# Later parameter and constant loads in a two-layer trunk, a small extra TensorE matmul before the rotary projections, and a reworked softmax normalisation with changed attention pacing

A Trainium2 kernel in Tile, reviewed for correctness before it was run.

## The reference

~~~python
import jax, jax.numpy as jnp
from jax import lax
import numpy as np
D_MODEL = 1024
BATCH = 1
SEQ = 256
DEPTH = 2
CONV_WIDTH = D_MODEL
CONV_K = 3
ATTN_GROUPS = ((128, 1), (512, 4), (2048, 16))
HEADS_PER_GROUP = 8
HEAD_DIM = 64
ATTN_BLK = 128
ATTN_OUT = HEADS_PER_GROUP * HEAD_DIM
ROPE_THETA = 10000.0
GMLP_WIDTH = D_MODEL
GMLP_GROUPS = 8
GMLP_GROUP_DIM = GMLP_WIDTH // GMLP_GROUPS
GMLP_CHUNK = 128
D_FF = ((-(-8 * D_MODEL // 3)) + 255) // 256 * 256
ALPHA = (2 * DEPTH) ** 0.25
BETA = (8 * DEPTH) ** -0.25
LN_EPS = 1e-5
GROUP_COL = HEADS_PER_GROUP * HEAD_DIM
SPLIT_SIZES = ([D_MODEL] * 3 + [CONV_WIDTH] * 3 + [GROUP_COL] * (3 * len(ATTN_GROUPS)) + [GMLP_WIDTH] * 2)
N_IN = sum(SPLIT_SIZES)
kernel_name = 'hybrid_conv_dilattn_gmlp_deepnorm'
def layer_norm(x, g, b):
    x32 = x.astype(jnp.float32)
    mu = jnp.mean(x32, axis=-1, keepdims=True)
    var = jnp.mean(jnp.square(x32 - mu), axis=-1, keepdims=True)
    y = (x32 - mu) * lax.rsqrt(var + LN_EPS) * g.astype(jnp.float32) + b.astype(jnp.float32)
    return y.astype(x.dtype)
def rope(t, positions):
    half = HEAD_DIM // 2
    inv_freq = ROPE_THETA ** (-jnp.arange(half, dtype=jnp.float32) / half)
    ang = positions.astype(jnp.float32)[..., None] * inv_freq
    cos = jnp.cos(ang)[:, :, None, :]
    sin = jnp.sin(ang)[:, :, None, :]
    t32 = t.astype(jnp.float32)
    t1, t2 = t32[..., :half], t32[..., half:]
    return jnp.concatenate([t1 * cos - t2 * sin, t2 * cos + t1 * sin], axis=-1).astype(t.dtype)
def short_conv_mixer(b_gate, c_gate, h, conv_w):
    z = c_gate * h
    conv = lax.conv_general_dilated(
        z, conv_w[:, None, :].astype(z.dtype), window_strides=(1,), padding=[(CONV_K - 1, 0)],
        dimension_numbers=('NWC', 'WIO', 'NWC'), feature_group_count=CONV_WIDTH)
    return b_gate * conv
def dilated_window_attention(q, k, v, window, dil):
    B, S, H, Dh = q.shape
    steps = window // dil
    span = dil * ATTN_BLK
    s_pad = -(-S // span) * span
    L = s_pad // dil
    nb = L // ATTN_BLK
    pad = ((0, 0), (0, s_pad - S), (0, 0), (0, 0))
    def fold(a):
        a = jnp.pad(a, pad).reshape(B, L, dil, H, Dh).transpose(0, 2, 1, 3, 4)
        return a.reshape(B, dil, nb, ATTN_BLK, H, Dh)
    qb, kb, vb = fold(q), fold(k), fold(v)
    blk_pad = ((0, 0), (0, 0), (1, 0), (0, 0), (0, 0), (0, 0))
    kw = jnp.concatenate([jnp.pad(kb, blk_pad)[:, :, :-1], kb], axis=3)
    vw = jnp.concatenate([jnp.pad(vb, blk_pad)[:, :, :-1], vb], axis=3)
    s = jnp.einsum('brnqhd,brnkhd->brnhqk', qb, kw).astype(jnp.float32) * (HEAD_DIM ** -0.5)
    qi = jnp.arange(ATTN_BLK)[:, None] + ATTN_BLK
    ki = jnp.arange(2 * ATTN_BLK)[None, :]
    dist = qi - ki
    band = (dist >= 0) & (dist <= steps)
    first = (jnp.arange(nb)[:, None, None] == 0) & (ki[None] < ATTN_BLK)
    valid = band[None] & jnp.logical_not(first)
    s = jnp.where(valid[None, None, :, None], s, -jnp.inf)
    lse = jax.nn.logsumexp(s, axis=-1)
    p = jnp.exp(s - lse[..., None]).astype(v.dtype)
    o = jnp.einsum('brnhqk,brnkhd->brnqhd', p, vw)
    o = o.reshape(B, dil, L, H, Dh).transpose(0, 2, 1, 3, 4).reshape(B, s_pad, H, Dh)[:, :S]
    lse = lse.transpose(0, 1, 2, 4, 3).reshape(B, dil, L, H).transpose(0, 2, 1, 3).reshape(B, s_pad, H)[:, :S]
    return o, lse
def dilated_attention_mixer(qkv_parts, positions):
    B, S, _ = qkv_parts[0].shape
    outs, lses = [], []
    for g, (window, dil) in enumerate(ATTN_GROUPS):
        q = rope(qkv_parts[3 * g].reshape(B, S, HEADS_PER_GROUP, HEAD_DIM), positions)
        k = rope(qkv_parts[3 * g + 1].reshape(B, S, HEADS_PER_GROUP, HEAD_DIM), positions)
        v = qkv_parts[3 * g + 2].reshape(B, S, HEADS_PER_GROUP, HEAD_DIM)
        o, lse = dilated_window_attention(q, k, v, window, dil)
        outs.append(o)
        lses.append(lse)
    wts = jax.nn.softmax(jnp.stack(lses, axis=0), axis=0)
    o = sum(wts[g][..., None].astype(outs[g].dtype) * outs[g] for g in range(len(ATTN_GROUPS)))
    return o.reshape(B, S, ATTN_OUT)
def chunked_spatial_gating(u_pre, v_pre, ln_g, ln_b, w_s, b_s):
    B, S, _ = u_pre.shape
    u = jax.nn.gelu(u_pre, approximate=False)
    v = layer_norm(jax.nn.gelu(v_pre, approximate=False), ln_g, ln_b)
    n = S // GMLP_CHUNK
    vc = v.reshape(B, n, GMLP_CHUNK, GMLP_GROUPS, GMLP_GROUP_DIM)
    tril = jnp.tril(jnp.ones((GMLP_CHUNK, GMLP_CHUNK), dtype=w_s.dtype))
    w_causal = w_s * tril[None]
    sp = jnp.einsum('gij,bnjgc->bnigc', w_causal, vc) + b_s.T[None, None, :, :, None]
    return u * sp.reshape(B, S, GMLP_WIDTH)
def setup_inputs(seed: int = 0) -> dict:
    key = jax.random.key(seed)
    ks = jax.random.split(key, 24)
    f32 = jnp.float32
    def nrm(k, shape, fan_in, scale=1.0):
        return jax.random.normal(k, shape, f32) * (scale * fan_in ** -0.5)
    col_scale = np.ones((N_IN,), np.float32)
    off = 3 * D_MODEL + 3 * CONV_WIDTH
    for g in range(len(ATTN_GROUPS)):
        vs = off + (3 * g + 2) * GROUP_COL
        col_scale[vs:vs + GROUP_COL] = BETA
    x = jax.random.normal(ks[0], (BATCH, SEQ, D_MODEL), f32)
    offset = jax.random.randint(ks[1], (BATCH, 1), 0, 4096, dtype=jnp.int32)
    positions = (offset + jnp.arange(SEQ, dtype=jnp.int32)[None, :]).astype(jnp.int32)
    return {
        'x': x,
        'positions': positions,
        'w_in': nrm(ks[2], (DEPTH, D_MODEL, N_IN), D_MODEL) * jnp.asarray(col_scale),
        'conv_w': nrm(ks[3], (DEPTH, CONV_K, CONV_WIDTH), CONV_K),
        'gmlp_ln_g': 1.0 + 0.02 * jax.random.normal(ks[4], (DEPTH, GMLP_WIDTH), f32),
        'gmlp_ln_b': 0.02 * jax.random.normal(ks[5], (DEPTH, GMLP_WIDTH), f32),
        'w_s': nrm(ks[6], (DEPTH, GMLP_GROUPS, GMLP_CHUNK, GMLP_CHUNK), GMLP_CHUNK),
        'b_s': 1.0 + 0.1 * jax.random.normal(ks[7], (DEPTH, GMLP_GROUPS, GMLP_CHUNK), f32),
        'p_a': nrm(ks[8], (DEPTH, CONV_WIDTH, D_MODEL), CONV_WIDTH, BETA),
        'p_b': nrm(ks[9], (DEPTH, ATTN_OUT, D_MODEL), ATTN_OUT, BETA),
        'p_c': nrm(ks[10], (DEPTH, GMLP_WIDTH, D_MODEL), GMLP_WIDTH, BETA),
        'w_o': nrm(ks[11], (DEPTH, D_MODEL, D_MODEL), D_MODEL, BETA),
        'ln1_g': 1.0 + 0.02 * jax.random.normal(ks[12], (DEPTH, D_MODEL), f32),
        'ln1_b': 0.02 * jax.random.normal(ks[13], (DEPTH, D_MODEL), f32),
        'w_gate': nrm(ks[14], (DEPTH, D_MODEL, D_FF), D_MODEL),
        'w_up': nrm(ks[15], (DEPTH, D_MODEL, D_FF), D_MODEL, BETA),
        'w_down': nrm(ks[16], (DEPTH, D_FF, D_MODEL), D_FF, BETA),
        'ln2_g': 1.0 + 0.02 * jax.random.normal(ks[17], (DEPTH, D_MODEL), f32),
        'ln2_b': 0.02 * jax.random.normal(ks[18], (DEPTH, D_MODEL), f32),
    }
def reference(x, positions, w_in, conv_w, gmlp_ln_g, gmlp_ln_b, w_s, b_s, p_a, p_b, p_c, w_o,
              ln1_g, ln1_b, w_gate, w_up, w_down, ln2_g, ln2_b):
    split_points = np.cumsum(np.array(SPLIT_SIZES))[:-1].tolist()
    n_attn = 3 * len(ATTN_GROUPS)
    for l in range(DEPTH):
        proj = x @ w_in[l].astype(x.dtype)
        parts = jnp.split(proj, split_points, axis=-1)
        g_a, g_b, g_c = (jax.nn.sigmoid(p) for p in parts[0:3])
        y_a = short_conv_mixer(parts[3], parts[4], parts[5], conv_w[l])
        y_b = dilated_attention_mixer(parts[6:6 + n_attn], positions)
        y_c = chunked_spatial_gating(parts[6 + n_attn], parts[7 + n_attn], gmlp_ln_g[l], gmlp_ln_b[l],
                                     w_s[l], b_s[l])
        m = g_a * (y_a @ p_a[l]) + g_b * (y_b @ p_b[l]) + g_c * (y_c @ p_c[l])
        x = layer_norm(ALPHA * x + m @ w_o[l], ln1_g[l], ln1_b[l])
        h = jax.nn.silu(x @ w_gate[l]) * (x @ w_up[l])
        x = layer_norm(ALPHA * x + h @ w_down[l], ln2_g[l], ln2_b[l])
    return x
_drawn_inputs = setup_inputs
def setup_inputs(seed=0):
    import zlib
    import numpy as np
    out = dict(_drawn_inputs(seed))
    spreads = {}
    factors = {'gmlp_ln_g': 50.831, 'gmlp_ln_b': 48.495, 'b_s': 6.37, 'p_b': 4.326}
    for name, (base, spread) in spreads.items():
        noise = np.random.default_rng([zlib.crc32(name.encode()), seed]).standard_normal(out[name].shape)
        drawn = base * np.exp(spread * noise) if base else spread * noise
        out[name] = __import__('jax').numpy.asarray(drawn.astype(out[name].dtype))
    for name, factor in factors.items():
        out[name] = (out[name] * factor).astype(out[name].dtype)
    return out
~~~

## The kernel before

This version passed the check below.

~~~python
import math
from collections import deque
from contextlib import ExitStack
import numpy as np
import concourse.bass as bass
import concourse.tile as tile
from concourse import mybir
from concourse._compat import with_exitstack
F32 = mybir.dt.float32
F32R = mybir.dt.float32r
I32 = mybir.dt.int32
AF = mybir.ActivationFunctionType
OP = mybir.AluOpType
D = 1024
S = 256
DEPTH = 2
HD = 64
NH = 8
NG = 3
DIL = (1, 4, 16)
GCOL = NH * HD
DFF = 2816
N_IN = 12800
OFF_GATE = 0
OFF_B = 3 * D
OFF_C = 4 * D
OFF_H = 5 * D
OFF_ATT = 6 * D
OFF_U = OFF_ATT + 9 * GCOL
OFF_V = OFF_U + D
ALPHA = (2 * DEPTH) ** 0.25
EPS = 1e-5
NEG = -1.0e30
MAGIC = 12582912.0
PIECE = 512
RAW = 3
NS = 72
SPARE = 11
TICK = 1300
CALM = 8
LOW = 4
HIGH = 8
TOP = 10
WAIT = 5
PACE = 0.4
C_ID = 0
C_FREQ = 128
C_SGN = C_FREQ + 1
C_TRI = C_SGN + 1
C_M = C_TRI + 128
C_N = C_M + 2 * 512
TWO_PI = 2 * math.pi
PI_PARTS = (6.283203125, -1.7818063497543335e-05, 2.4308402678243113e-10)
PI_REST = -1.7817820655182004e-05
T20 = (0.053710938, -0.00010341406, 3.8022847e-09)
T9 = (0.4873047, 2.6166439e-05, 9.111355e-09)
def constants():
    c = np.zeros((128, C_N), np.float32)
    i = np.arange(128)
    c[:, C_ID:C_ID + 128] = np.eye(128)
    tok = np.arange(S).reshape(128, 2).T.reshape(-1)
    for t in range(2):
        own = slice(t * 128, (t + 1) * 128)
        m = C_M + t * 512
        for g, (keys, n) in enumerate(((slice(0, S), S), (own, 128), (own, 128))):
            dist = tok[own, None] - tok[None, keys]
            ok = (dist >= 0) & (dist % DIL[g] == 0) & (dist <= 128 * DIL[g])
            c[:, m:m + n] = np.where(ok, 0.0, NEG)
            m += n
    c[:, C_TRI:C_TRI + 128] = i[:, None] <= i[None, :]
    c[:, C_FREQ] = (10000.0 ** (-(i % 32) / 32.0)).astype(np.float32)
    c[:, C_SGN] = np.where(i % 64 < 32, -1.0, 1.0)
    return c
@with_exitstack
def trunk(ctx: ExitStack, tc: tile.TileContext, a, out):
    nc = tc.nc
    V = nc.vector
    PS = bass.MemoryType.PSUM
    cp = ctx.enter_context(tc.tile_pool(name="cp", bufs=1))
    wp = ctx.enter_context(tc.tile_pool(name="wp", bufs=RAW))
    sl = ctx.enter_context(tc.tile_pool(name="sl", bufs=NS))
    tp = ctx.enter_context(tc.tile_pool(name="tp", bufs=2))
    pa = ctx.enter_context(tc.tile_pool(name="pa", bufs=4, space=PS))
    pt = ctx.enter_context(tc.tile_pool(name="pt", bufs=4, space=PS))
    ctx.enter_context(tc.manual_schedule())
    live = [0]
    def flat(name, dt=F32):
        live[0] += 1
        assert live[0] <= NS, name
        return sl.tile([128, 512], dt, tag="slot", name=name)
    def slot(name, dt=F32):
        return flat(name, dt).rearrange("p (b s) -> p b s", b=2)
    def free(n=1):
        live[0] -= n
    def small(name, shape, bufs=2):
        return tp.tile(list(shape), F32, tag=name, name=name, bufs=bufs)
    def acc():
        return pa.tile([128, 512], F32, tag="acc", name="acc")
    def trp():
        return pt.tile([128, 512], F32, tag="trp", name="trp")
    con = cp.tile([128, C_N], F32, name="con")
    ident = con[:, C_ID:C_ID + 128]
    xt = cp.tile([128, 2, D], F32, name="xt")
    xh = cp.tile([128, 8, S], F32R, name="xh")
    xl = cp.tile([128, 8, S], F32R, name="xl")
    cos = cp.tile([128, S], F32, name="cos")
    sin = cp.tile([128, S], F32, name="sin")
    eps = cp.tile([128, 1], F32, name="eps")
    half_pi = cp.tile([128, 1], F32, name="half_pi")
    cnt = dict(loaded=0, split=0, made=0, front=0, hold=3, calm=0)
    panels = []
    class Panel:
        def __init__(self, src, kc, nw):
            self.src, self.kc, self.nw = src, kc, nw
            self.n = kc * nw // PIECE
            self.h, self.l = [], []
        def load(self, parts=1, between=lambda: None):
            self.raw = wp.tile([128, 2048], F32, tag="raw", name="raw")
            raw = self.raw[:, :self.kc * self.nw].rearrange("p (k n) -> p k n", k=self.kc)
            src = self.src.rearrange("(k p) n -> p k n", p=128)
            n = self.kc // parts
            for i in range(0, self.kc, n):
                nc.sync.dma_start(raw[:, i:i + n], src[:, i:i + n])
                if i == 0:
                    between()
        def piece(self):
            r = self.raw[:, len(self.h) * PIECE:(len(self.h) + 1) * PIECE]
            h, l = flat("wh", F32R), flat("wl", F32R)
            split(h, l, r)
            self.h.append(h)
            self.l.append(l)
        def at(self, k, c, n):
            i, o = divmod(k * self.nw + c, PIECE)
            while len(self.h) <= i:
                piece()
            cnt["front"] = max(cnt["front"], self.first + i + 1)
            return self.h[i][:, o:o + n], self.l[i][:, o:o + n]
    def split(h, l, src):
        nc.scalar.activation(h, src, AF.Copy)
        V.tensor_tensor(l, src, h.bitcast(F32), op=OP.subtract)
    def load_to(n, *x):
        while cnt["loaded"] < min(n, len(panels)):
            panels[cnt["loaded"]].load(*x)
            cnt["loaded"] += 1
    def piece():
        p = panels[cnt["split"]]
        load_to(cnt["split"] + 1)
        p.piece()
        cnt["made"] += 1
        if len(p.h) == p.n:
            cnt["split"] += 1
            load_to(cnt["split"] + RAW)
    def used(n=1):
        free(2 * n)
    hooks = deque()
    slow = deque()
    timed = []
    clock = [0, 0, 0]
    def soon(n, f):
        timed.append((clock[1] + n, f))
    def tick():
        clock[1] += 1
        loaded = False
        while timed and timed[0][0] <= clock[1]:
            timed.pop(0)[1]()
            loaded = True
        if hooks:
            hooks.popleft()()
        clock[2] += PACE if slow else 0
        if clock[2] >= 1:
            clock[2] -= 1
            slow.popleft()()
            loaded = True
        lead = cnt["made"] - cnt["front"]
        if clock[1] <= cnt["calm"] and lead >= CALM:
            n = 0
        elif lead < LOW:
            n = 2
        elif loaded:
            n = 1 if lead < HIGH else 0
        elif slow:
            n = 2 if lead < TOP else 1
        else:
            n = 1 + (clock[1] % 2 and not hooks)
        for _ in range(n):
            if cnt["made"] != cnt["hold"] and cnt["split"] < len(panels) and live[0] + 2 + SPARE <= NS:
                piece()
    def spend(ns):
        clock[0] += ns
        if clock[0] >= TICK:
            clock[0] -= TICK
            tick()
    def mm3(o, hl, rhs_h, rhs_l, first, last):
        nc.tensor.matmul(o, lhsT=hl[0], rhs=rhs_h, start=first, stop=False)
        nc.tensor.matmul(o, lhsT=hl[0], rhs=rhs_l, start=False, stop=False)
        nc.tensor.matmul(o, lhsT=hl[1], rhs=rhs_h, start=False, stop=last)
    def feat(p, rhs):
        ps = acc()
        for b in range(2):
            for k in range(p.kc):
                mm3(ps[:, b * S:(b + 1) * S], p.at(k, b * 128, 128), *rhs(k), k == 0, k == p.kc - 1)
                if b == 1 and k % 2 == 1:
                    used()
                if b == 0 or k < p.kc - 1:
                    spend(327)
        spend(327)
        return ps.rearrange("p (b s) -> p b s", b=2)
    def toks(ps, lhs, p, k, c, n, first, last):
        h, l = p.at(k, c, n)
        nc.tensor.matmul(ps, lhsT=lhs[0], rhs=h, start=first, stop=False)
        nc.tensor.matmul(ps, lhsT=lhs[0], rhs=l, start=False, stop=False)
        nc.tensor.matmul(ps, lhsT=lhs[1], rhs=h, start=False, stop=last)
        if not last:
            spend(1.28 * n)
    def xf(k):
        return xh[:, k, :], xl[:, k, :]
    def by_residue(x):
        if len(x.shape) == 2:
            return x.rearrange("p (q m) -> p m q", m=2)
        return x.rearrange("p b (q m) -> p b m q", m=2)
    def xres(k, t):
        return by_residue(xh[:, k, :])[:, t], by_residue(xl[:, k, :])[:, t]
    def xtok(k, t):
        c = slice(t * 128, (t + 1) * 128)
        return xh[:, k, c], xl[:, k, c]
    def ytok(y, k, t):
        c = slice(t * 128, (t + 1) * 128)
        return y[k // 2][0][:, k % 2, c], y[k // 2][1][:, k % 2, c]
    def to_features(t, q):
        ps = trp()
        for k in range(4):
            nc.tensor.transpose(ps[:, k * 128:(k + 1) * 128], xt[:, t, (4 * q + k) * 128:(4 * q + k + 1) * 128], ident)
        c = (slice(None), slice(4 * q, 4 * q + 4), slice(t * 128, (t + 1) * 128))
        split(xh[c], xl[c], ps.rearrange("p (k s) -> p k s", k=4))
    def load_gb(g, b, dma=nc.gpsimd.dma_start):
        gb = []
        for v in (g, b):
            for h in range(2):
                s = flat("gb")
                dma(s, v[h * 512:(h + 1) * 512].partition_broadcast(128))
                gb.append(s)
        return gb
    def norm(src, stats, gb, done=lambda h: None):
        mv = small("mv", (128, 2))
        V.bn_aggr(mv, stats.rearrange("p a b -> p (a b)"))
        sd = small("sd", (128, 4))
        mean = mv[:, 0:1]
        nc.scalar.activation(sd[:, 0:1], mv[:, 1:2], AF.Sqrt, bias=eps)
        V.tensor_scalar(sd[:, 3:4], mv[:, 1:2], EPS, None, op0=OP.add)
        V.scalar_tensor_tensor(src[0], src[0], mean, gb[0], op0=OP.subtract, op1=OP.mult)
        V.reciprocal(sd[:, 1:2], sd[:, 0:1])
        V.scalar_tensor_tensor(sd[:, 2:3], sd[:, 1:2], sd[:, 3:4], sd[:, 1:2], op0=OP.mult, op1=OP.mult)
        V.tensor_scalar(sd[:, 3:4], sd[:, 2:3], -0.5, 1.5, op0=OP.mult, op1=OP.add)
        V.tensor_tensor(sd[:, 0:1], sd[:, 3:4], sd[:, 1:2], op=OP.mult)
        V.scalar_tensor_tensor(src[0], src[0], sd[:, 0:1], gb[2], op0=OP.mult, op1=OP.add)
        done(0)
        V.scalar_tensor_tensor(src[1], src[1], mean, gb[1], op0=OP.subtract, op1=OP.mult)
        V.scalar_tensor_tensor(src[1], src[1], sd[:, 0:1], gb[3], op0=OP.mult, op1=OP.add)
        done(1)
    def x_half(t, h):
        return xt[:, t, h * 512:(h + 1) * 512]
    x_st = {}
    def resid(t, h, ps):
        V.scalar_tensor_tensor(x_half(t, h), x_half(t, h), ALPHA, ps, op0=OP.mult, op1=OP.add)
        if h == 0:
            x_st[t] = small("xst", (128, 2, 6))
        V.bn_stats(x_st[t][:, h, :], x_half(t, h))
    rope = {}
    def rope_load():
        hooks.append(lambda: nc.sync.dma_start(con, a["con"]))
        rope["pos"] = flat("pos").bitcast(I32)[:, :S]
        hooks.append(lambda: nc.sync.dma_start(rope["pos"], a["positions"][0].partition_broadcast(128)))
    def rope_tables():
        pos = rope["pos"]
        T = [slot(f"rt{i}") for i in range(3)]
        todo = []
        class Later:
            def __getattr__(self, name):
                return lambda *x, **y: todo.append((getattr(nc.vector, name), x, y))
        V = Later()
        ang, n3, n2, fr, w = [T[i // 2][:, i % 2, :] for i in range(5)]
        def rnd(o, i, s):
            V.tensor_scalar(o, i, s, MAGIC, op0=OP.mult, op1=OP.add)
            V.tensor_scalar(o, o, MAGIC, None, op0=OP.subtract)
        def less(o, n, s):
            V.scalar_tensor_tensor(o, n, -s, o, op0=OP.mult, op1=OP.add)
        V.tensor_copy(ang.rearrange("p (m q) -> p m q", m=2), by_residue(pos))
        V.tensor_scalar(ang, ang, con[:, C_FREQ:C_FREQ + 1], None, op0=OP.mult)
        rnd(n3, ang, 2.0 ** -20)
        less(ang, n3, 2.0 ** 20)
        rnd(n2, ang, 2.0 ** -9)
        less(ang, n2, 2.0 ** 9)
        rnd(w, ang, 1.0 / TWO_PI)
        for s in PI_PARTS:
            less(ang, w, s)
        def turns(o, n, parts):
            V.tensor_scalar(o, n, parts[0], None, op0=OP.mult)
            rnd(w, o, 1.0)
            V.tensor_tensor(o, o, w, op=OP.subtract)
            for s in parts[1:]:
                V.scalar_tensor_tensor(o, n, s, o, op0=OP.mult, op1=OP.add)
        turns(fr, n3, T20)
        turns(sin, n2, T9)
        V.tensor_tensor(fr, fr, sin, op=OP.add)
        rnd(w, fr, 1.0)
        V.tensor_tensor(fr, fr, w, op=OP.subtract)
        V.scalar_tensor_tensor(ang, fr, TWO_PI, ang, op0=OP.mult, op1=OP.add)
        rnd(w, ang, 1.0 / TWO_PI)
        less(ang, w, PI_PARTS[0])
        less(ang, w, PI_REST)
        V.tensor_scalar(ang, ang, 3.1415925, -3.1415925, op0=OP.min, op1=OP.max)
        todo.append((nc.scalar.activation, (sin, ang, AF.Sin), {}))
        V.tensor_scalar(sin, sin, con[:, C_SGN:C_SGN + 1], None, op0=OP.mult)
        V.scalar_tensor_tensor(w, ang, -1.0, ang, op0=OP.mult, op1=OP.min)
        todo.append((nc.scalar.activation, (cos, w, AF.Sin), dict(bias=half_pi)))
        for i in range(0, len(todo), 2):
            def two(i=i):
                for f, x, y in todo[i:i + 2]:
                    f(*x, **y)
            hooks.append(two)
        hooks.append(lambda: free(4))
        for t in range(2):
            hooks.append(lambda t=t: nc.sync.dma_start(xt[:, t, :], a["x"][0, t * 128:(t + 1) * 128, :]))
    def layer(L, steps):
        first, final = L == 0, L == DEPTH - 1
        w_in = a["w_in"][L]
        st = {}
        def win(c, n=256, k=8, k0=0):
            return Panel(w_in[k0 * 128:(k0 + k) * 128, c:c + n], k, n)
        def half(w, kh, nh):
            return Panel(w[kh * 512:(kh + 1) * 512, nh * 512:(nh + 1) * 512], 4, 512)
        def params():
            def dma(*x):
                if first:
                    hooks.append(lambda: nc.sync.dma_start(*x))
                else:
                    nc.gpsimd.dma_start(*x)
            st["gb"] = load_gb(a["gmlp_ln_g"][L], a["gmlp_ln_b"][L], dma)
            ws = [flat(f"ws{q}").rearrange("p (g j) -> p g j", g=4) for q in range(2)]
            for q in range(2):
                dma(ws[q], a["w_s"][L][:, 4 * q:4 * q + 4])
            st["bs"] = [flat(f"bs{q}") for q in range(2)]
            for q in range(2):
                dma(st["bs"][q], a["b_s"][L][4 * q:4 * q + 4].rearrange("g i -> (g i)").partition_broadcast(128))
            st["cw"] = small("cw", (128, 3, 8))
            dma(st["cw"], a["conv_w"][L])
            st["wsT"] = ws
            def spatial(q):
                V.tensor_tensor(ws[q], ws[q], con[:, None, C_TRI:C_TRI + 128].to_broadcast([128, 4, 128]), op=OP.mult)
            st["later"] = [lambda: spatial(0), lambda: spatial(1)]
        def turn_x(t, wait):
            cnt["calm"] = clock[1] + wait + 2
            hooks.extend([lambda: None] * wait + [lambda q=q: to_features(t, q) for q in range(2)])
        v_t = {}
        def gv(P):
            sts = [small("gst", (128, 2, 6)) for t in range(2)]
            def done(t, nh, ps):
                v_t[t, nh] = flat(f"gv{t}{nh}")
                nc.scalar.activation(v_t[t, nh], ps, AF.Gelu)
                V.bn_stats(sts[t][:, nh, :], v_t[t, nh])
                if nh == 1:
                    norm([v_t[t, h] for h in range(2)], sts[t], st["gb"])
                spend(656)
            def part(ps, t, nh, kh):
                for k in range(4 * kh, 4 * kh + 4):
                    toks(ps, xtok(k, t), P[2 * nh + kh], k % 4, 0, 512, k == 0, k == 7)
                    if t:
                        used()
            if first:
                for nh in range(2):
                    ps = [acc(), acc()]
                    for k in range(8):
                        if nh == 0 and k < 6:
                            x_part(k + 2)
                            piece()
                            cnt["hold"] = cnt["made"] if k < 5 else None
                        for t in range(2):
                            toks(ps[t], xtok(k, t), P[2 * nh + k // 4], k % 4, 0, 512, k == 0, k == 7)
                        used()
                    for t in range(2):
                        done(t, nh, ps[t])
            else:
                for t in range(2):
                    for nh in range(2):
                        ps = acc()
                        for kh in range(2):
                            part(ps, t, nh, kh)
                        done(t, nh, ps)
                        if t == nh == 0:
                            turn_x(1, 2)
            free(4)
            if first:
                rope_tables()
            for f in st["later"]:
                hooks.extend([lambda: None] * 3 + [f])
        c = OFF_V
        steps.append(([win(c + nh * 512, 512, 4, k0) for nh in range(2) for k0 in (0, 4)], gv))
        va = {}
        def av(g):
            def f(P):
                ps = [acc(), acc()]
                for k in range(8):
                    for t in range(2):
                        toks(ps[t], xres(k, t), P[k // 4], k % 4, 0, 512, k == 0, k == 7)
                    used()
                for t in range(2):
                    va[g, t] = flat(f"va{g}{t}")
                    nc.scalar.activation(va[g, t], ps[t], AF.Copy)
                    spend(656)
            return f
        for g in range(NG):
            c = OFF_ATT + (3 * g + 2) * GCOL
            steps.append(([win(c, 512, 4, 0), win(c, 512, 4, 4)], av(g)))
        qk = {}
        def stack(hf, w, r):
            up, dn = slice(0, 64), slice(64, 128)
            kh = None
            if w:
                kh = slot("kh", F32R)
                nc.scalar.activation(kh, r, AF.Copy)
            for i, (own, other) in enumerate(((up, dn), (dn, up))):
                s = slot("stack", F32R)
                if w:
                    nc.scalar.activation(s[other], r[own], AF.Copy)
                    V.tensor_tensor(s[own], r[own], kh[own].bitcast(F32), op=OP.subtract)
                else:
                    nc.scalar.activation(s[own], r[own], AF.Copy)
                    V.tensor_tensor(s[other], r[own], s[own].bitcast(F32), op=OP.subtract)
                qk[hf, "s", w, i] = s
            qk[hf, "kh"] = kh
            free()
        def rot(hf, g, w):
            def f(P):
                ps = feat(P[0], xf)
                r, sw = slot(f"qk{hf}{g}{w}"), slot("sw")
                nc.scalar.activation(r.rearrange("p b (m q) -> p b m q", m=2), by_residue(ps), AF.Copy)
                for o, i in ((0, 32), (32, 0), (64, 96), (96, 64)):
                    nc.sync.dma_start(sw[o:o + 32], r[i:i + 32])
                qk[hf, g, w] = r
                def turned():
                    V.tensor_tensor(r, r, cos[:, None, :].to_broadcast([128, 2, S]), op=OP.mult)
                    V.tensor_tensor(sw, sw, sin[:, None, :].to_broadcast([128, 2, S]), op=OP.mult)
                    V.tensor_tensor(r, r, sw, op=OP.add)
                    free()
                    if g == 0:
                        stack(hf, w, r)
                soon(8, turned)
                if w == 1 and g == NG - 1:
                    soon(12, lambda: attend(hf))
            return f
        yb = {}
        def attend(hf):
            state = {}
            def scores(b):
                own = [slice(t * 128, (t + 1) * 128) for t in range(2)]
                rows = [slice(0, 64), slice(64, 128)]
                both = [(t, r) for t in range(2) for r in range(2)]
                ps = {i: trp() for i in both}
                for t, r in both:
                    q, k = qk[hf, "s", 0, r], qk[hf, "s", 1, r]
                    nc.tensor.matmul(ps[t, r][:, :S], lhsT=q[:, b, own[t]], rhs=k[:, b, :], start=True, stop=False)
                for t, r in both:
                    q, k, d = qk[hf, "s", 0, r], qk[hf, "kh"], rows[r]
                    nc.tensor.matmul(ps[t, r][:, :S], lhsT=q[d, b, own[t]], rhs=k[d, b, :], start=False, stop=True)
                for t in range(2):
                    for g in range(1, NG):
                        for r, d in enumerate(rows):
                            q, k = qk[hf, g, 0], qk[hf, g, 1]
                            nc.tensor.matmul(ps[t, r][:, (g + 1) * 128:(g + 2) * 128], lhsT=q[d, b, own[t]], rhs=k[d, b, own[t]], start=True, stop=True)
                for t, r in both:
                    p = flat("p")
                    ml = small("ml", (128, 4), 8)
                    V.tensor_tensor_reduce(p, ps[t, r], con[:, C_M + t * 512:C_M + (t + 1) * 512], -0.125, 3.0e38, OP.add, OP.min, ml[:, 0:1])
                    nc.scalar.activation(p, p, AF.Exp, bias=ml[:, 0:1], scale=-1.0, accum_out=ml[:, 1:2])
                    state["p", b, t, r] = (p, ml)
            def normal(b, t):
                for r in range(2):
                    p, ml = state["p", b, t, r]
                    V.reciprocal(ml[:, 2:3], ml[:, 1:2])
                    V.tensor_scalar(p, p, ml[:, 2:3], None, op0=OP.mult)
            def turn(b, t):
                for r in range(2):
                    p = state["p", b, t, r][0]
                    pT = state["t", b, t, r] = flat("pT")
                    ps = trp()
                    for i in range(4):
                        nc.tensor.transpose(ps[:, i * 128:(i + 1) * 128], p[:, i * 128:(i + 1) * 128], ident)
                    nc.scalar.activation(pT, ps, AF.Copy)
                    free()
            def pv(b):
                o = acc()
                for t in range(2):
                    for i, (g, kt) in enumerate(((0, 0), (0, 1), (1, t), (2, t))):
                        for r in range(2):
                            h = 4 * hf + 2 * b + r
                            nc.tensor.matmul(o[64 * r:64 * r + 64, t * 128:(t + 1) * 128], lhsT=va[g, kt][:, h * 64:(h + 1) * 64],
                                             rhs=state["t", b, t, r][:, i * 128:(i + 1) * 128], start=(i == 0), stop=(i == 3))
                free(4)
                if b == 0:
                    yb[hf] = (slot(f"ybh{hf}", F32R), slot(f"ybl{hf}", F32R))
                split(by_residue(yb[hf][0][:, b, :]), by_residue(yb[hf][1][:, b, :]),
                      o[:, :S].rearrange("p (m q) -> p m q", m=2))
                if b == 1:
                    free(15 if hf else 9)
                    st["attended"] = hf + 1
            def go(*fs):
                slow.append(lambda: [f(*x) for f, *x in fs])
            go((scores, 0))
            go()
            go((normal, 0, 0))
            go((normal, 0, 1))
            go((scores, 1))
            go((turn, 0, 0))
            go((normal, 1, 0), (turn, 0, 1))
            go((normal, 1, 1))
            go((pv, 0))
            go((turn, 1, 0))
            go((turn, 1, 1))
            go()
            go((pv, 1))
        for hf in range(2):
            for g in range(NG):
                for w in range(2):
                    steps.append(([win(OFF_ATT + (3 * g + w) * GCOL + hf * 256)], rot(hf, g, w)))
        ya = {}
        def conv(j, which):
            def f(P):
                ps = feat(P[0], xf)
                cw = st["cw"]
                if which == 0:
                    st["c"] = slot("cc")
                    nc.scalar.activation(st["c"], ps, AF.Copy)
                elif which == 1:
                    z = st["c"]
                    y = st["y"] = slot("cy")
                    V.tensor_tensor(z, z, ps, op=OP.mult)
                    for i in (2, 1, 0):
                        for b in range(2):
                            w, n = cw[:, i, 2 * j + b:2 * j + b + 1], 2 - i
                            if n == 0:
                                V.tensor_scalar(y[:, b, :], z[:, b, :], w, None, op0=OP.mult)
                            else:
                                V.scalar_tensor_tensor(y[:, b, n:], z[:, b, :S - n], w, y[:, b, n:], op0=OP.mult, op1=OP.add)
                    free()
                else:
                    y = st["y"]
                    V.tensor_tensor(y, y, ps, op=OP.mult)
                    ya[j] = (slot(f"yah{j}", F32R), slot(f"yal{j}", F32R))
                    split(ya[j][0], ya[j][1], y)
                    free()
            return f
        for j in range(4):
            for i, c in enumerate((OFF_C, OFF_H, OFF_B)):
                steps.append(([win(c + j * 256)], conv(j, i)))
        yc = {}
        def gu(j):
            def f(P):
                sp = acc()
                for b in range(2):
                    g = 2 * j + b
                    for n in range(2):
                        vv = v_t[n, g // 4][:, (g % 4) * 128:(g % 4 + 1) * 128]
                        nc.tensor.matmul(sp[:, (2 * b + n) * 128:(2 * b + n + 1) * 128], lhsT=vv, rhs=st["wsT"][g // 4][:, g % 4, :], start=True, stop=True)
                s = slot("sp")
                for b in range(2):
                    g = 2 * j + b
                    V.tensor_tensor(s[:, b, :].rearrange("p (n i) -> p n i", n=2),
                                    sp[:, b * 256:(b + 1) * 256].rearrange("p (n i) -> p n i", n=2),
                                    st["bs"][g // 4][:, None, (g % 4) * 128:(g % 4 + 1) * 128].to_broadcast([128, 2, 128]), op=OP.add)
                ps = feat(P[0], xf)
                u = slot("u")
                nc.scalar.activation(u, ps, AF.Gelu)
                V.tensor_tensor(u, u, s, op=OP.mult)
                yc[j] = (slot(f"ych{j}", F32R), slot(f"ycl{j}", F32R))
                split(yc[j][0], yc[j][1], u)
                free(2)
                if j == 3:
                    free(8)
            return f
        for j in range(4):
            steps.append(([win(OFF_U + j * 256)], gu(j)))
        mT = {}
        def gate(j, i):
            def f(P):
                ps = feat(P[0], xf)
                s = st["g", i] = slot(f"sg{i}")
                nc.scalar.activation(s, ps, AF.Sigmoid)
            return f
        def branch(j, i, y):
            def f(P):
                while i == 1 and st.get("attended") != 2:
                    slow.popleft()()
                ps = feat(P[0], lambda k: (y[k // 2][0][:, k % 2, :], y[k // 2][1][:, k % 2, :]))
                s = st["g", i]
                V.tensor_tensor(s, s, ps, op=OP.mult)
                if i:
                    m = st["g", 0]
                    V.tensor_tensor(m, m, s, op=OP.add)
                    free()
                if i == 2:
                    mT[j] = (slot(f"mh{j}", F32R), slot(f"ml{j}", F32R))
                    split(mT[j][0], mT[j][1], st["g", 0])
                    free()
                if j == 3:
                    free((8, 4, 8)[i])
                    if i == 0:
                        st["gb"] = load_gb(a["ln1_g"][L], a["ln1_b"][L])
            return f
        for j in range(4):
            n = slice(j * 256, (j + 1) * 256)
            for i in range(3):
                steps.append(([win(OFF_GATE + i * D + j * 256)], gate(j, i)))
            steps.append(([Panel(a["p_a"][L][:, n], 8, 256)], branch(j, 0, ya)))
            steps.append(([Panel(a["p_b"][L][:, n], 4, 256)], branch(j, 1, yb)))
            steps.append(([Panel(a["p_c"][L][:, n], 8, 256)], branch(j, 2, yc)))
        def wo(P):
            for t in range(2):
                for nh in range(2):
                    ps = acc()
                    for k in range(8):
                        toks(ps, ytok(mT, k, t), P[2 * nh + k // 4], k % 4, 0, 512, k == 0, k == 7)
                        if t:
                            used()
                    resid(t, nh, ps)
                    if nh == 0:
                        spend(656)
                norm([x_half(t, h) for h in range(2)], x_st[t], st["gb"])
                turn_x(t, WAIT)
                spend(656)
            free(12)
        steps.append(([half(a["w_o"][L], kh, nh) for nh in range(2) for kh in range(2)], wo))
        hT = {}
        def ff_first(P):
            for j in range(2):
                hT[j] = (slot(f"hh{j}", F32R), slot(f"hl{j}", F32R))
            for t in range(2):
                for j in range(2):
                    ps = acc()
                    for w in range(2):
                        for k in range(8):
                            toks(ps[:, w * 256:(w + 1) * 256], xtok(k, t), P[2 * j + w], k, 0, 256, k == 0, k == 7)
                            if t and k % 2 == 1:
                                used()
                        if w == 0:
                            spend(328)
                    s = flat("hs")[:, :256]
                    nc.scalar.activation(s, ps[:, :256], AF.Silu)
                    V.tensor_tensor(s, s, ps[:, 256:], op=OP.mult)
                    def turn_h(s=s, t=t, j=j):
                        pp = trp()
                        for b in range(2):
                            nc.tensor.transpose(pp[:, b * 128:(b + 1) * 128], s[:, b * 128:(b + 1) * 128], ident)
                        c = (slice(None), slice(None), slice(t * 128, (t + 1) * 128))
                        split(hT[j][0][c], hT[j][1][c], pp[:, :256].rearrange("p (b s) -> p b s", b=2))
                        free()
                    hooks.extend([lambda: None] * 2 + [turn_h])
                    spend(328)
        def ff_gate(j):
            def f(P):
                ps = feat(P[0], xf)
                s = st["s"] = slot("hs")
                nc.scalar.activation(s, ps, AF.Silu)
            return f
        def ff_up(j):
            def f(P):
                ps = feat(P[0], xf)
                s = st["s"]
                V.tensor_tensor(s, s, ps, op=OP.mult)
                hT[j] = (slot(f"hh{j}", F32R), slot(f"hl{j}", F32R))
                split(hT[j][0], hT[j][1], s)
                free()
            return f
        ff = [Panel(a[w][L][:, j * 256:(j + 1) * 256], 8, 256) for j in range(11) for w in ("w_gate", "w_up")]
        steps.append((ff[:4], ff_first))
        for j in range(2, 11):
            steps.append(([ff[2 * j]], ff_gate(j)))
            steps.append(([ff[2 * j + 1]], ff_up(j)))
        dn = {}
        def down(j):
            def f(P):
                for t in range(2):
                    for kk in range(2):
                        for nh in range(2):
                            if j == 0 and kk == 0:
                                dn[t, nh] = acc()
                            toks(dn[t, nh], ytok(hT, 2 * j + kk, t), P[0], kk, nh * 512, 512, j == 0 and kk == 0, False)
                            if t:
                                used()
                free(2)
                if j == 4:
                    st["gb"] = load_gb(a["ln2_g"][L], a["ln2_b"][L])
            return f
        def down_last(P):
            def done(t, h):
                if final:
                    nc.sync.dma_start(out.rearrange("b (t p) d -> (b p) t d", p=128)[:, t, h * 512:(h + 1) * 512], x_half(t, h))
            for t in range(2):
                for nh in range(2):
                    for j in range(LAST, 11):
                        for kk in range(2):
                            toks(dn[t, nh], ytok(hT, 2 * j + kk, t), P[j - LAST], kk, nh * 512, 512, False, j == 10 and kk == 1)
                            if t:
                                used()
                    resid(t, nh, dn[t, nh])
                    if nh == 0:
                        spend(656)
                norm([x_half(t, h) for h in range(2)], x_st[t], st["gb"], lambda h, t=t: done(t, h))
                if not final and t == 0:
                    turn_x(t, WAIT)
                spend(656)
            free(4 + 2 * (11 - LAST))
        LAST = 7
        dp = [Panel(a["w_down"][L][j * 256:(j + 1) * 256, :], 2, 1024) for j in range(11)]
        for j in range(LAST):
            steps.append(([dp[j]], down(j)))
        steps.append((dp[LAST:], down_last))
        return params
    steps, starts = [], {}
    for L in range(DEPTH):
        n = len(steps)
        starts[n] = layer(L, steps)
    for P, _ in steps:
        for p in P:
            p.first = panels[-1].first + panels[-1].n if panels else 0
            panels.append(p)
    x_raw = [flat("xT").rearrange("p (k s) -> p k s", k=2) for q in range(4)]
    xT = a["xT"].rearrange("(k p) s -> p k s", p=128)
    for k in range(2):
        nc.scalar.dma_start(x_raw[0][:, k], xT[:, k])
    load_to(1, 4)
    for q in range(1, 4):
        nc.scalar.dma_start(x_raw[q], xT[:, 2 * q:2 * q + 2])
    load_to(2, 4)
    load_to(RAW)
    def x_part(k):
        r = x_raw[k // 2][:, k % 2]
        if k == 0:
            V.tensor_copy(xh[:, k], r)
        else:
            nc.scalar.activation(xh[:, k], r, AF.Copy)
        V.tensor_tensor(xl[:, k], r, xh[:, k].bitcast(F32), op=OP.subtract)
        if k == 7:
            free(4)
    idle = small("idle", (128, 64), 1)
    V.memset(idle, 0.0)
    V.memset(eps, EPS)
    V.memset(half_pi, math.pi / 2)
    warm = trp()
    def busy(n):
        for _ in range(n):
            nc.tensor.matmul(warm[:64, :64], lhsT=idle, rhs=idle, start=True, stop=True)
    hooks.extend([lambda: None] * 4)
    starts[0]()
    rope_load()
    busy(22)
    for k in range(2):
        x_part(k)
        piece()
    piece()
    for i, (P, f) in enumerate(steps):
        if i and i in starts:
            starts[i]()
        f(P)
    assert not hooks and not slow and live[0] == 0, (len(hooks), live)
_INS = ['x', 'positions', 'w_in', 'conv_w', 'gmlp_ln_g', 'gmlp_ln_b', 'w_s', 'b_s', 'p_a', 'p_b', 'p_c', 'w_o',
        'ln1_g', 'ln1_b', 'w_gate', 'w_up', 'w_down', 'ln2_g', 'ln2_b']
def kernel(**inputs):
    import concourse.bacc as _bacc
    from concourse.bass_utils import run_bass_kernel_spmd as _run
    nc = _bacc.Bacc("TRN2", target_bir_lowering=False, num_devices=1)
    arrays, aps = {}, {}
    for name in _INS:
        arrays[f"in_{name}"] = np.ascontiguousarray(inputs[name])
    arrays["in_con"] = constants()
    arrays["in_xT"] = np.ascontiguousarray(np.asarray(inputs["x"])[0].T)
    arrays["in_w_s"] = np.ascontiguousarray(np.asarray(inputs["w_s"]).transpose(0, 3, 1, 2))
    arrays["in_conv_w"] = np.ascontiguousarray(np.asarray(inputs["conv_w"]).reshape(DEPTH, 3, 8, 128).transpose(0, 3, 1, 2))
    for name, v in arrays.items():
        aps[name[3:]] = nc.dram_tensor(name, v.shape, mybir.dt.from_np(v.dtype), kind="ExternalInput").ap()
    out = nc.dram_tensor("out", (1, S, D), F32, kind="ExternalOutput").ap()
    with tile.TileContext(nc) as tc:
        trunk(tc, aps, out)
    r = _run(nc, [arrays], core_ids=[0])
    return r.results[0]["out"]
~~~

## The change

The change takes DMA traffic off the start of the kernel. The constant table is loaded in two parts, and the spatial weights, biases, conv taps, masks and residual input are queued on the sync engine after the first gMLP step. A small matmul on the identity makes TensorE wait for the first constants early, before the rotary projections. The softmax scaling moves from VectorE to ScalarE, and two empty steps in the attention schedule give it time before the transposes.

~~~diff
--- before.py
+++ after.py
@@ -211,8 +211,10 @@
         nc.tensor.matmul(ps, lhsT=lhs[0], rhs=l, start=False, stop=False)
         nc.tensor.matmul(ps, lhsT=lhs[1], rhs=h, start=False, stop=last)
         if not last:
             spend(1.28 * n)
+    def kick():
+        nc.tensor.matmul(trp()[:, :32], lhsT=ident, rhs=ident[:, :32], start=True, stop=True)
     def xf(k):
         return xh[:, k, :], xl[:, k, :]
     def by_residue(x):
         if len(x.shape) == 2:
@@ -266,9 +268,9 @@
             x_st[t] = small("xst", (128, 2, 6))
         V.bn_stats(x_st[t][:, h, :], x_half(t, h))
     rope = {}
     def rope_load():
-        hooks.append(lambda: nc.sync.dma_start(con, a["con"]))
+        hooks.append(lambda: nc.sync.dma_start(con[:, :C_TRI], a["con"][:, :C_TRI]))
         rope["pos"] = flat("pos").bitcast(I32)[:, :S]
         hooks.append(lambda: nc.sync.dma_start(rope["pos"], a["positions"][0].partition_broadcast(128)))
     def rope_tables():
         pos = rope["pos"]
@@ -318,10 +320,8 @@
                 for f, x, y in todo[i:i + 2]:
                     f(*x, **y)
             hooks.append(two)
         hooks.append(lambda: free(4))
-        for t in range(2):
-            hooks.append(lambda t=t: nc.sync.dma_start(xt[:, t, :], a["x"][0, t * 128:(t + 1) * 128, :]))
     def layer(L, steps):
         first, final = L == 0, L == DEPTH - 1
         w_in = a["w_in"][L]
         st = {}
@@ -329,26 +329,30 @@
             return Panel(w_in[k0 * 128:(k0 + k) * 128, c:c + n], k, n)
         def half(w, kh, nh):
             return Panel(w[kh * 512:(kh + 1) * 512, nh * 512:(nh + 1) * 512], 4, 512)
         def params():
-            def dma(*x):
+            def queue(*x):
+                hooks.append(lambda: nc.sync.dma_start(*x))
+            st["gb"] = load_gb(a["gmlp_ln_g"][L], a["gmlp_ln_b"][L], queue if first else nc.gpsimd.dma_start)
+            def more():
+                ws = st["wsT"] = [flat(f"ws{q}").rearrange("p (g j) -> p g j", g=4) for q in range(2)]
+                st["bs"] = [flat(f"bs{q}") for q in range(2)]
+                st["cw"] = small("cw", (128, 3, 8))
+                dmas = [(st["cw"], a["conv_w"][L])]
                 if first:
-                    hooks.append(lambda: nc.sync.dma_start(*x))
-                else:
-                    nc.gpsimd.dma_start(*x)
-            st["gb"] = load_gb(a["gmlp_ln_g"][L], a["gmlp_ln_b"][L], dma)
-            ws = [flat(f"ws{q}").rearrange("p (g j) -> p g j", g=4) for q in range(2)]
-            for q in range(2):
-                dma(ws[q], a["w_s"][L][:, 4 * q:4 * q + 4])
-            st["bs"] = [flat(f"bs{q}") for q in range(2)]
-            for q in range(2):
-                dma(st["bs"][q], a["b_s"][L][4 * q:4 * q + 4].rearrange("g i -> (g i)").partition_broadcast(128))
-            st["cw"] = small("cw", (128, 3, 8))
-            dma(st["cw"], a["conv_w"][L])
-            st["wsT"] = ws
-            def spatial(q):
-                V.tensor_tensor(ws[q], ws[q], con[:, None, C_TRI:C_TRI + 128].to_broadcast([128, 4, 128]), op=OP.mult)
-            st["later"] = [lambda: spatial(0), lambda: spatial(1)]
+                    dmas.append((con[:, C_TRI:], a["con"][:, C_TRI:]))
+                for q in range(2):
+                    dmas.append((ws[q], a["w_s"][L][:, 4 * q:4 * q + 4]))
+                    dmas.append((st["bs"][q], a["b_s"][L][4 * q:4 * q + 4].rearrange("g i -> (g i)").partition_broadcast(128)))
+                if first:
+                    for t in range(2):
+                        dmas.append((xt[:, t, :], a["x"][0, t * 128:(t + 1) * 128, :]))
+                for x in dmas:
+                    hooks.append(lambda x=x: nc.sync.dma_start(*x))
+                    hooks.append(lambda: None)
+                for q in range(2):
+                    hooks.append(lambda q=q: V.tensor_tensor(ws[q], ws[q], con[:, None, C_TRI:C_TRI + 128].to_broadcast([128, 4, 128]), op=OP.mult))
+            st["later"] = more
         def turn_x(t, wait):
             cnt["calm"] = clock[1] + wait + 2
             hooks.extend([lambda: None] * wait + [lambda q=q: to_features(t, q) for q in range(2)])
         v_t = {}
@@ -390,10 +394,9 @@
                             turn_x(1, 2)
             free(4)
             if first:
                 rope_tables()
-            for f in st["later"]:
-                hooks.extend([lambda: None] * 3 + [f])
+            hooks.append(st["later"])
         c = OFF_V
         steps.append(([win(c + nh * 512, 512, 4, k0) for nh in range(2) for k0 in (0, 4)], gv))
         va = {}
         def av(g):
@@ -430,8 +433,10 @@
             qk[hf, "kh"] = kh
             free()
         def rot(hf, g, w):
             def f(P):
+                if hf == g == w == 0:
+                    kick()
                 ps = feat(P[0], xf)
                 r, sw = slot(f"qk{hf}{g}{w}"), slot("sw")
                 nc.scalar.activation(r.rearrange("p b (m q) -> p b m q", m=2), by_residue(ps), AF.Copy)
                 for o, i in ((0, 32), (32, 0), (64, 96), (96, 64)):
@@ -476,9 +481,9 @@
             def normal(b, t):
                 for r in range(2):
                     p, ml = state["p", b, t, r]
                     V.reciprocal(ml[:, 2:3], ml[:, 1:2])
-                    V.tensor_scalar(p, p, ml[:, 2:3], None, op0=OP.mult)
+                    nc.scalar.activation(p, p, AF.Copy, scale=ml[:, 2:3])
             def turn(b, t):
                 for r in range(2):
                     p = state["p", b, t, r][0]
                     pT = state["t", b, t, r] = flat("pT")
@@ -509,8 +514,10 @@
             go()
             go((normal, 0, 0))
             go((normal, 0, 1))
             go((scores, 1))
+            go()
+            go()
             go((turn, 0, 0))
             go((normal, 1, 0), (turn, 0, 1))
             go((normal, 1, 1))
             go((pv, 0))
~~~

## The check

The check is the build for the chip, then a run in the instruction-level simulator with its race detector on. The run must end, and the outputs must be finite and agree with the reference within bounds. The ways it can end:

A. it passes
B. a data race: two accesses to the same memory (SBUF, PSUM or DRAM) that nothing orders, a PSUM bank conflict among them
C. a semaphore race: a wait that different increments can meet, or an increment or clear that is not ordered with a wait and can change what the wait sees
D. deadlock or hang: instructions wait on each other for ever, whether the build finds the cycle, the simulator stops, or the run times out
E. NaN or inf turns up in an output or on the way
F. wrong values: finite, but they differ from the reference by more than the check allows
G. a read of memory that was never written or still holds another tile's data, or an access out of bounds
H. the build refuses the kernel: no space, an operand or instruction that the hardware rules do not allow, or a check of the builder such as low-precision accumulation
I. the chip stops the program with an error

## The review, before the run

The kernel runs under `tc.manual_schedule()`, and traced order is the order that Tile protects. The main risk is a deferred load traced after its first reader. Slot counts come next.

**Constants.** `con[:, :C_TRI]` covers columns 0–129: identity, frequency and sign. The start queue is 4 empty hooks, 4 `gb` loads, this load and `pos`, 10 in all. `gv` in layer 0 spends about 32 × 655 ns, or 16 ticks of 1300, so all ten run inside it. The `gb` loads take ticks 5–8, before `norm`. `kick()` and the rope tables come later.

**`more`.** `rope_tables` queues 39 operations in pairs, giving 20 hooks, plus one for `free(4)`. `more` is therefore about the 22nd tick after `gv`. The three `av` steps give about 24 ticks, and each `rot` gives 4. `more` adds 8 DMAs with gaps and two triangle multiplies, ending near tick 40.
- `cw` is read by `conv` after tick 72, and its load is traced near 23.
- The masks in `con[:, C_TRI:]` are read by `scores` from about tick 62, and their load is traced near 25.
- The triangle multiplies are queued after the loads of `ws` and the triangle.
- `xt` is first read by `resid` in `wo`, far later.
- In layer 1 the queue is shorter. The `turn_x(1, 2)` hooks are queued before `more`, so `to_features` is not delayed. `con` is already complete.

**Closures.** `lambda x=x` and `lambda q=q` bind per iteration, and `queue(*x)` has its own tuple per call. `st["wsT"]`, `st["bs"]` and `st["cw"]` are looked up when the steps run.

**SBUF slots (NS = 72).** Totals balance: `free(8)` in `gu` still covers four `v_t`, two `ws` and two `bs`. Ordinary splitting stops at 61 live slots, leaving 11 for other allocations.
- In layer 1, `more` adds 4 after `gv` has freed its four `gb`, so about 66 at most. The former `params` took 8 at once.
- The empty `go()` entries lengthen one attention half from 13 to 15 steps. At 0.4 per tick, half 0 reaches `pv(0)` about 5 ticks later and half 1 about 10.
- A heavy overlap is half 1 against the first `gu`. It holds `v_t` 4, `ws`/`bs` 4, `va` 6, qk 9, p/pT 9, `yb` 2, `ya` 8, `yc` 2 and about 4 temporaries, which is 48. A full panel of four pieces makes 56.
- Forced splits happen only when no lead remains, so they stay near that figure.
- A `scores` burst of 4 plus the end of a step fits in the 11 spare.

**Attention order.** `slow` is FIFO, so half 1 still follows half 0. `branch` with `i == 1` drains `slow` until `attended` is 2, so `yb` exists before use. The final assert still finds both queues empty.

**PSUM.** `kick` takes one `trp` bank, writes `[:, :32]` with start and stop, and nobody reads it, like `warm`. Its `trp` slot is reused only in traced order. Later users of that bank open with `start=True` or a transpose, so leftover written-bits do no harm. Shapes are legal: K = 128, M = 128, N = 32, all fp32.

**ScalarE normalisation.** `nc.scalar.activation(p, p, AF.Copy, scale=ml[:, 2:3])` takes a `[128, 1]` fp32 scale, a form that the Trainium skill's "ScalarE: Activation LUTs" page allows for ACTIVATE. The reciprocal on VectorE writes that column first, and Tile orders ScalarE behind it. The transpose then waits for ScalarE. In-place use matches the existing `AF.Exp` line, and the value is the same fp32 product.

**DMA.** Layer 1's spatial, bias and conv loads move from gpsimd to sync with access patterns that layer 0 already used there. Each waits only on earlier traced work, so no cycle arises. The two `con` writes are disjoint columns.

The place deserving least trust is `AF.Copy` with a pointer scale, since every earlier Copy here used the default scale. Next is the slot peak under the longer attention schedule. Neither shows a concrete fault.

A 92%, B 1%, C 0.5%, D 1.5%, E 0.5%, F 1.5%, G 1%, H 1.5%, I 0.5%.

Forecast: A

## The result

The version passed the check. It also gave the right result on a Trainium2 chip.

## An earlier try

An earlier version of this change read memory that it had not written, or went out of bounds:

~~~text
RuntimeError: Attempt to read data for sbuf tensor con_75 (id: 6) accessed memory that's uninitialized
~~~

From that version to this one:

~~~diff
--- before.py
+++ after.py
@@ -213,7 +213,7 @@
         if not last:
             spend(1.28 * n)
     def kick():
-        nc.tensor.matmul(trp()[:, :32], lhsT=con[:, C_M:C_M + 128], rhs=con[:, C_M + 256:C_M + 288], start=True, stop=True)
+        nc.tensor.matmul(trp()[:, :32], lhsT=ident, rhs=ident[:, :32], start=True, stop=True)
     def xf(k):
         return xh[:, k, :], xl[:, k, :]
     def by_residue(x):
~~~

## Which parts matter

Each of these was run through the same check:

- the change without its part at lines 270 to 270 (from `hooks.append(lambda: nc.sync.dma_start(con, a["con"]))`) of the kernel before: passed the check

## Why

**Kick and the split constant load.** Tile orders a read behind a write that is traced before it, so the place of each load in the trace decides.

`con[:, :C_TRI]` covers columns 0 to 129. Its load is the ninth hook at the start, behind four empty hooks and four `gb` loads. One hook is popped per tick. `gv` in layer 0 spends about 20,974 ns, which is 16 ticks of 1300 with 174 ns left over. The load is therefore traced inside `gv`. `kick()` is traced at the first `rot` and reads only `ident`, columns 0 to 127.

**The earlier try.** There `kick` read `con[:, C_M:C_M + 128]` and `con[:, C_M + 256:C_M + 288]`, which belong to the second load.
- After `gv` the queue holds 20 hooks from 39 rope operations, one `free(4)`, and then `more`, which is popped at tick 22.
- `more` queues the `cw` load (tick 23), an empty hook (24) and `(con[:, C_TRI:], a["con"][:, C_TRI:])` (25).
- Three `av` steps spend 3 × 10,487 ns. With the 174 ns left over that is 24 ticks.

So `kick` was traced after tick 24 and the load came at tick 25, inside the same `rot` step. At the read no write to those columns had been traced, so there was nothing to wait for. The simulator reported `con_75` as uninitialized. Changing only the operands of that matmul gave the version that passes.

**The other readers of late loads.** Counted from the end of `gv`, `scores` first reads the masks near tick 62, and `conv` reads `cw` after tick 72. The triangle multiplies are the last two hooks of `more`, behind the loads of `ws` and the triangle. `gu` reads `wsT` and `bs` after all twelve `rot` and twelve `conv` steps, and `xt` waits until `resid` in `wo`. In layer 0 the triangle multiplies trail their `ws` loads by 12 and 9 ticks, in an order the queue fixes; the margins of `scores`, `conv`, `gu` and `xt` are tens of ticks. `kick` was the one reader within a tick of the second load.

**The run with a part left out.** With line 270 kept as in the kernel before, the whole `con` is loaded early and the check still passes. The split at that line is not needed for correctness. By the code, the earlier `kick` would also have been safe with that whole load; that combination was not run.

**ScalarE normalisation.** `nc.scalar.activation(p, p, AF.Copy, scale=ml[:, 2:3])` reads a reciprocal that VectorE wrote in the line before, and the transposes in `turn` read `p` later in the trace. Tile orders both. The factor is the same as in the VectorE line it replaces. The empty `go()` entries trace no instruction of their own and shift later work in the trace; nothing in the code makes them necessary for correct values.

**Slots and PSUM.** The version built, so `assert live[0] <= NS` held throughout, as did the final assert that `hooks` and `slow` are empty. `kick` writes one `trp` bank that nobody reads, and later users of the tag open with `start=True` or a transpose.

**What is not settled.** The real peak of live slots is not shown. The new normalisation, the empty steps and the later loads were not run separately. Whether `kick` or the later loads save time is not shown either.

## On a chip

This version also gave the right result on a Trainium2 chip, so its values are settled for that run; its speed is shown nowhere. The earlier try is reported only from the check. By the code nobody reads the output of `kick`, so on a chip its unwritten operand columns might have left the result unchanged; this was not run.

## The review in hindsight

The forecast was right. The deciding step was to trace each deferred load against its first reader: "columns 0–129: identity, frequency and sign", followed by "`kick()` and the rope tables come later." The remark that the masks' load "is traced near 25" also agrees with the count.

One flaw is real. The review named the pointer scale on `AF.Copy` as the place deserving least trust, then the slot peak. The earlier try shows the narrow place was the operand of `kick`. The review had the numbers for it: three `av` steps give about 24 ticks and the second constant load is near 25. It listed `scores` at tick 62 as the reader of the masks, but did not say that `kick` sits one tick ahead of the mask load and is safe only because its operands lie below column 130.

## What to carry to other kernels

When one load of a constant table is split and part of it is deferred, list every reader by column range, including matmuls whose result is thrown away, and place each reader against the load in traced order. Where loads come from a queue drained by a running clock, count the ticks exactly: in the earlier try a read was traced after tick 24 and its load at tick 25. Tile cannot order a read behind a write that has not yet been traced.
